# A change to a kernel

A Trainium2 kernel in raw Bass. Each change is traced through the code before it is run; then its result is given, and at the end why.

## The inputs

From the reference program:

~~~python
D_MODEL = 1024
BATCH = 1
SEQ = 128
DEPTH = 2
DEC_BATCH = 1
DEC_SEQ = 512
PAST_LEN = 128
GRID_W = 64
HEAD_DIM = 64
ATT_HEADS = 8
ATT_KV = 2
ATT_GROUP = ATT_HEADS // ATT_KV
WIN_HEADS = 8
WIN_KV = 2
WIN_GROUP = WIN_HEADS // WIN_KV
WINDOW = 128
Q_BLOCK = 128
ML_HEADS = 4
ML_DK = 64
ML_DV = 128
ML_CHUNK = 128
BRANCH_W = 512
N_BRANCH = 3
ROPE_THETA = 10000.0
AXIS_DIM = HEAD_DIM // 2
LN_EPS = 1e-6
RMS_EPS = 1e-6
F32 = jnp.float32
SPLIT_SIZES = (
    ATT_HEADS * HEAD_DIM, ATT_KV * HEAD_DIM, ATT_KV * HEAD_DIM, BRANCH_W,
    ML_HEADS * ML_DK, ML_HEADS * ML_DK, ML_HEADS * ML_DV, ML_HEADS * ML_DV,
    4 * ML_HEADS, BRANCH_W,
    WIN_HEADS * HEAD_DIM, WIN_KV * HEAD_DIM, WIN_KV * HEAD_DIM, BRANCH_W,
    N_BRANCH * D_MODEL,
)
N_IN = sum(SPLIT_SIZES)
kernel_name = 'hybrid_diffusion_prefix_trunk'
_drawn_inputs = setup_inputs
def setup_inputs(seed: int = 0) -> dict:
    key = jax.random.key(seed)
    ks = jax.random.split(key, 21)
    D = D_MODEL
    beta = (8.0 * DEPTH) ** -0.25
    def nrm(k, shape, scale=1.0):
        return jax.random.normal(k, shape, F32) * scale
    gate_bias_base = jnp.array([0.0, 3.0, 0.0, 3.0], F32)[None, :, None]
    return {
        'x_prompt': nrm(ks[0], (BATCH, SEQ, D)),
        'x_sample': nrm(ks[1], (DEC_BATCH, DEC_SEQ, D)),
        'cache_attn_k': nrm(ks[2], (DEC_BATCH, DEPTH, ATT_KV, PAST_LEN, HEAD_DIM)),
        'cache_attn_v': nrm(ks[3], (DEC_BATCH, DEPTH, ATT_KV, PAST_LEN, HEAD_DIM)),
        'cache_win_k': nrm(ks[4], (DEC_BATCH, DEPTH, WIN_KV, PAST_LEN, HEAD_DIM)),
        'cache_win_v': nrm(ks[5], (DEC_BATCH, DEPTH, WIN_KV, PAST_LEN, HEAD_DIM)),
        'state_mlstm_C': nrm(ks[6], (DEC_BATCH, DEPTH, 2, ML_HEADS, ML_DV, ML_DK), 0.1),
        'state_mlstm_n': nrm(ks[7], (DEC_BATCH, DEPTH, 2, ML_HEADS, ML_DK), 0.3),
        'state_mlstm_m': nrm(ks[8], (DEC_BATCH, DEPTH, 2, ML_HEADS)),
        'c': nrm(ks[9], (DEC_BATCH, D)),
        'c_ctx': nrm(ks[10], (D,)),
        'w_mod': nrm(ks[11], (DEPTH, D, 3 * D), 0.5 * D ** -0.5),
        'b_mod': nrm(ks[12], (DEPTH, 3 * D), 0.02),
        'w_in': nrm(ks[13], (DEPTH, D, N_IN), D ** -0.5),
        'qk_gain': 1.0 + nrm(ks[14], (DEPTH, 2, HEAD_DIM), 0.02),
        'sink_logit': nrm(ks[15], (DEPTH, WIN_KV, WIN_GROUP), 0.5),
        'mlstm_gate_bias': gate_bias_base + nrm(ks[16], (DEPTH, 4, ML_HEADS), 0.1),
        'w_branch': nrm(ks[17], (DEPTH, N_BRANCH, BRANCH_W, D), BRANCH_W ** -0.5),
        'w_out': nrm(ks[18], (DEPTH, D, D), beta * D ** -0.5),
        'ln_gain': 1.0 + nrm(ks[19], (DEPTH, D), 0.02),
        'ln_bias': nrm(ks[20], (DEPTH, D), 0.02),
    }
def setup_inputs(seed=0):
    import zlib
    import numpy as np
    out = dict(_drawn_inputs(seed))
    spreads = {}
    factors = {'cache_attn_k': 8.0,
     'cache_attn_v': 8.0,
     'cache_win_k': 8.0,
     'cache_win_v': 8.0,
     'state_mlstm_C': 8.0,
     'state_mlstm_n': 7.556,
     'state_mlstm_m': 7.739,
     'qk_gain': 2.736,
     'sink_logit': 64.0}
    for name, (base, spread) in spreads.items():
        noise = np.random.default_rng([zlib.crc32(name.encode()), seed]).standard_normal(out[name].shape)
        drawn = base * np.exp(spread * noise) if base else spread * noise
        out[name] = jnp.asarray(drawn.astype(out[name].dtype))
    for name, factor in factors.items():
        out[name] = (out[name] * factor).astype(out[name].dtype)
    return out
~~~

## The kernel

This version passes the check below. Parts that the changes do not touch are left out, as marked.

~~~python
from contextlib import ExitStack
import concourse.bass as bass
from concourse import mybir
F32 = mybir.dt.float32
F32R = mybir.dt.float32r
BF16 = mybir.dt.bfloat16
ALU = mybir.AluOpType
ACT = mybir.ActivationFunctionType
AX = mybir.AxisListType
P = 128
DEPTH = 2
D = 1024
KD = D // P
LT = 4
T = LT + 1
TOK = T * P
# ... lines 17 to 22 left out
HALF = 512
SCALE = HD ** -0.5
EPS = 1e-6
ALPHA = (2.0 * DEPTH) ** 0.25
# ... lines 27 to 38 left out
def mlstm_slots():
    slots = [[] for _ in range(4 * T)]
# ... lines 41 to 66 left out
        self.first = {}
# ... lines 68 to 73 left out
        self.by_act = {}
        self.slot = {}
        self.before = {}
        self.holder = {}
        self.turn = 0
    def add(self, layer, key, matrix, blocks, *columns, slots=None, of=None, by_act=False, last=T - 1):
        self.first[layer, key] = len(self.items)
        self.chunk[key] = blocks // 2
        for i, k in enumerate(range(0, blocks, 2)):
            p = len(self.items)
            same = [q for q in range(p) if (self.items[q][0] == "mod") == (matrix == "mod")]
            self.inner.append(sum(q not in self.last for q in same) if matrix != "mod" else len(same))
            self.loaded.append(16 * len(columns) + (self.loaded[p - 3] if p >= 3 else 0))
            if matrix != "mod":
                self.order[p] = len(self.splits)
                self.splits.append(p)
                name = slots[i] if slots else None
                if name is None:
                    name = ("w0", "w1")[self.turn % 2]
                    self.turn += 1
                self.slot[p] = name
                self.before[p] = self.holder.get(name)
                self.holder[name] = p
            if by_act:
                self.by_act[p] = len(self.by_act)
            self.items.append((matrix, layer if of is None else of, k, columns))
        if matrix != "mod":
            self.last[len(self.items) - 1] = (layer, (*key, last))
class PsumPlan:
# ... lines 103 to 109 left out
        key = (self.layer, key)
        before = sorted({self.last[b] for b in banks if self.last[b]})
# ... lines 112 to 116 left out
    def roll(self, key):
        self.take(key, self.rolling % 8)
        self.rolling += 1
# ... lines 120 to 126 left out
KV_SLOTS = ("T1", "T2", "A1", "A2")
# ... lines 128 to 143 left out
    pieces, psum = Pieces(), PsumPlan()
    for l in range(DEPTH):
        psum.layer = l
# ... lines 147 to 155 left out
def plan_layer(l, pieces, psum):
    def add(*a, **k):
        pieces.add(l, *a, **k)
    kv_columns = [(base + NH * HD, 2 * KV * HD) for base in (COL_A, COL_C)]
    if l == 0:
        add(("kv",), "in", KD, *kv_columns)
        add(("A", "q"), "in", KD, (COL_A, HALF))
        for n in range(4):
# ... lines 164 to 170 left out
            if n == 0:
                for t in range(T):
                    psum.take(("kv", t), t)
# ... lines 174 to 180 stand in the diff
                psum.take(("xT", 0), 4, 5)
            psum.take(("kv", t), 6 - 4 * (t % 2))
# ... lines 183 to 185 left out
        psum.rolling = 1
    for br in MERGE_ORDER:
        if br != "B":
            base = COL_A if br == "A" else COL_C
            for name, col in (("q", 0), ("z", NH * HD + 2 * KV * HD)):
# ... lines 191 to 193 left out
                add((br, name), "in", KD, (base + col, HALF), slots=Z_SLOTS if z else None,
                    by_act=z and br == "A", last=3 if z else T - 1)
# ... lines 196 to 256 left out
        for hf in range(2):
# ... lines 258 to 275 left out
            psum.roll_pair(("mT", t))
    for hf in range(2):
# ... lines 278 to 284 stand in the diff
def trunk_kernel(nc, x_prompt, x_sample, cache_attn_k, cache_attn_v, cache_win_k, cache_win_v,
                 state_C, state_n, state_m, c, c_ctx, w_mod, b_mod, w_in, qk_gain, sink_logit,
                 gate_bias, w_branch, w_out, ln_gain, ln_bias, consts,
                 y_prompt, y_sample, new_attn_k, new_attn_v, new_win_k, new_win_v,
                 new_C, new_n, new_m):
    pieces, psum = plan_program()
    NP = len(pieces.items)
    ctx = ExitStack()
    with ctx:
# ... lines 294 to 298 left out
        def fixed(name, shape, dt, size=4):
            n = size
            for s in shape[1:]:
                n *= s
            n += -n % 32
            where = place[0]
            place[0] += n
            return at(name, shape, dt, where)
        def sem(name):
            return ctx.enter_context(nc.semaphore(name))
# ... lines 309 to 316 left out
        gate_bc = fixed("gate_bc", [P, 2, D], F32)
# ... lines 318 to 328 left out
        csil = fixed("csil", [P, KD, 32], F32)
        mrow = fixed("mrow", [P, 2, P], F32)
        bmod = fixed("bmod", [P, P], F32)
        gwraw = fixed("gwraw", [P, KD, 4 * MH], F32)
        gbias = fixed("gbias", [P, 1], F32)
# ... lines 334 to 339 stand in the diff
        stats2 = fixed("stats2", [P, T, 2, 6], F32)
        mv2 = fixed("mv2", [P, T, 2], F32)
        ve2 = fixed("ve2", [P, T], F32)
        rstd2 = fixed("rstd2", [P, T], F32)
# ... lines 344 to 371 left out
        xh = at("xh", [P, T, D], F32, arena)
# ... lines 373 to 379 left out
        slots = {name: at("slot_" + name, [P, 2, 2, HALF], F32R, a) for name, a in (
            ("T1", arena + 23040), ("T2", arena + 33280), ("A1", arena + 56832), ("A2", arena + 65024),
            ("M1", merged_at), ("M2", merged_at + 8192), ("Y1", y_at), ("Y2", y_at + 8192))}
        lnrow = at("lnrow", [P, 2, D], F32, arena + 44544)
        ot = at("ot", [P, 2, HALF], F32, arena + 52736)
# ... lines 385 to 414 left out
        pb = ctx.enter_context(nc.psum_tensor("pb", [P, 8, HALF], F32))
# ... lines 416 to 420 left out
        hi_by_act = sem("hi_by_act")
        split_used = sem("split_used")
        raw_hi = sem("raw_hi")
        mod_in = [sem(f"mod_in{i}") for i in range(16)]
        x_in = [sem(f"x_in{t}") for t in range(T)]
        x1_saved = [sem(f"x1_saved{t}") for t in range(T)]
        c_in, bmod_in, first_in = sem("c_in"), sem("bmod_in"), sem("first_in")
        init_dve, init_act, init_pe, init_pool = sem("init_dve"), sem("init_act"), sem("init_pe"), sem("init_pool")
        out_stored = sem("out_stored")
        def each(name):
            return [sem(f"{name}{l}") for l in range(DEPTH)]
        small_in = each("small_in")
        late_in = each("late_in")
        ln_var = each("ln_var")
        ln_rstd = each("ln_rstd")
        xn_var = each("xn_var")
        xn_rstd = each("xn_rstd")
# ... lines 438 to 441 left out
        xn_ready = each("xn_ready")
        x1_ready = each("x1_ready")
        centred = each("centred")
# ... lines 445 to 450 stand in the diff
        q_hi = each("q_hi")
        q_ready = each("q_ready")
# ... lines 453 to 482 left out
        def use(key, layer=None):
            return psum.use[here[0] if layer is None else layer, key]
        def wait_full(eng, key, layer=None):
            lead, n, _ = use(key, layer)
            eng.wait_ge(bank_full[lead], n)
        def wait_done(eng, key, layer=None):
            lead, n, _ = use(key, layer)
            eng.wait_ge(bank_done[lead], n)
        def bank_of(key):
            return use(key)[0]
        def full(key):
            return bank_full[bank_of(key)], 1
        def done(key):
            return bank_done[bank_of(key)], 1
        def bank(key, second=0):
# ... lines 498 to 501 left out
        def split_of(p):
            name = pieces.slot[p]
            return wsp[:, int(name[1]), :, :, :] if name[0] == "w" else slots[name]
# ... lines 505 to 534 left out
        def tile_cols(t):
            return slice(t * P, (t + 1) * P)
        @block.sync
        def _(sp):
# ... lines 539 to 546 left out
            for l in range(DEPTH):
# ... lines 548 to 619 left out
                for p in range(pieces.first[l, ("kv",)] + (3 if l == 0 else 0),
# ... lines 621 to 625 left out
                    if p == pieces.first[l, ("B", "G", 0)] + 3:
                        for d in range(2):
                            wait_done(sp, ("B", "CX", d))
# ... lines 629 to 634 left out
                    if p == pieces.first[l, ("out", 0)]:
                        sp.wait_ge(hy_ready[l], T)
                        wait_full(sp, ("B", "yT", T - 1))
                        for t in range(T):
                            if l:
                                sp.wait_ge(x1_saved[t], 16)
                            src = (x_prompt, y_prompt)[l][0, :, :] if t == LT else (x_sample, y_sample)[l][0, tile_cols(t), :]
                            sp.dma_start(xh[:, t, :], src).then_inc(late_in[l], 16)
                        for i, a in enumerate((ln_gain, ln_bias)):
                            sp.dma_start(lnrow[:, i, :], a[l:l + 1, :].to_broadcast([P, D])).then_inc(late_in[l], 16)
                    load_piece(p)
                if l + 1 < DEPTH:
                    sp.wait_ge(stored[l], 16 * 10)
# ... lines 648 to 658 stand in the diff
            pool.memset(mcol[:, :], 0.0).then_inc(init_pool, 1)
            pool.memset(gbias[:, :], 0.0).then_inc(init_pool, 1)
# ... lines 661 to 663 left out
            def inv_sqrt(dst, src, var, n, ready):
                pool.wait_ge(var, n)
                pool.tensor_tensor(dst, src, half_neg[:, 0:src.shape[1]], ALU.pow).then_inc(ready, 1)
            def split(p):
# ... lines 668 to 670 left out
                hi, lo = (split_of(p)[:, a, :, 0:width] for a in range(2))
                if p in pieces.by_act:
                    pool.wait_ge(hi_by_act, pieces.by_act[p] + 1)
                else:
                    copies += 1
                    pool.tensor_copy(hi, raw[:, p % 3, :, 0:width]).then_inc(raw_hi, 1)
                    pool.wait_ge(raw_hi, copies)
                for j in range(2):
                    ins = pool.tensor_tensor(lo[:, j, :], raw[:, p % 3, j, 0:width], hi[:, j, :].bitcast(F32), ALU.subtract)
                ins.then_inc(raw_used, 1)
            def chunk(l, *key):
                first = pieces.first[l, key]
                return range(first, first + pieces.chunk[key])
            def of_kv(l):
                inv_sqrt(rmsk[:, :], msk[:, :], k_var[l], 1, k_rstd[l])
            def of_q(l, t):
                inv_sqrt(rms[:, t, :], ms[:, t, :], q_var[l], t + 1, q_rstd[l])
            def of_out(l, t):
                inv_sqrt(rstd[:, t:t + 1], ve[:, t:t + 1], ln_var[l], t + 1, ln_rstd[l])
# ... lines 690 to 696 stand in the diff
            split(q[0])
            split(q[1])
# ... lines 699 to 715 left out
            kv, q, z = chunk(1, "kv"), chunk(1, "A", "q"), chunk(1, "A", "z")
# ... lines 717 to 748 left out
        def _(pe):
# ... lines 750 to 753 left out
            for l in range(DEPTH):
                here[0] = l
                def acquire(key):
                    for lead, n in use(key)[2]:
                        pe.wait_ge(bank_done[lead], n)
# ... lines 759 to 769 left out
                def start_step(n, i):
                    if i == 0:
                        acquire(("mod", n))
                    b = bank_of(("mod", n))
                    pe.wait_ge(mod_in[4 * n + i], 32)
                    for j in range(2):
                        modulation(b, 2 * i + j, stage[4 * n + i][:, j, :])
                    if i == 3:
                        pe.wait_ge(bmod_in, 32)
                        modulation_bias(b, 0, (2 * n, 2 * n + 1, KD + 2 * n, KD + 2 * n + 1)).then_inc(*full(("mod", n)))
                def keep_busy(n):
                    for _ in range(n):
                        pe.matmul(pb[:, 0, 0:P], ident[:, :], ident[:, :], start=True, stop=True)
                def turn_chunk(key, n):
# ... lines 784 to 790 stand in the diff
                    for i, t in steps:
                        p = first + i
# ... lines 793 to 795 left out
                        if i == 0:
                            acquire(keys[t])
                        if i == part[0] and tile_ready:
                            tile_ready(t)
                        dst = pb[:, bank_of(keys[t]), 0:width]
# ... lines 801 to 806 stand in the diff
                                               stop=(i == count - 1 and j == 1 and n == 2))
                        if i == count - 1:
                            mm.then_inc(*full(keys[t]))
                        elif t == T - 1:
# ... lines 811 to 813 left out
                def act_lhs(a, k, t):
                    return act_T[:, a, k, tile_cols(t)]
                def y_lhs(a, k, t):
                    return yT[:, a, k, tile_cols(t)]
                def project(chunk, lhs=act_lhs, **how):
                    product(chunk, lhs, {t: (*chunk, t) for t in range(T)}, **how)
                def transpose_blocks(key, src, n, ready=None):
# ... lines 821 to 824 left out
                    mm.then_inc(*full(key))
                def turn_input(k):
                    acquire(("xT", k))
                    for t in range(LT):
                        mm = pe.transpose(pb[:, bank_of(("xT", k)), tile_cols(t)], xh[:, t, tile_cols(k)], ident[:, :])
                    mm.then_inc(*full(("xT", k)))
                def turn_start(n):
# ... lines 832 to 836 left out
                    for i in range(2):
                        mm = pe.transpose(pb[:, b, tile_cols(2 + i)], xh[:, LT, tile_cols(2 * n + i)], ident[:, :])
# ... lines 839 to 848 stand in the diff
                if l == 0:
                    for i in range(4):
# ... lines 851 to 863 stand in the diff
                    for i in range(4):
                        acquire(("gate", i))
# ... lines 866 to 871 left out
                        mm.then_inc(*full(("gate", i)))
                def late_step(s):
                    chunks = LATE_CHUNKS[l]
                    n, i = divmod(s - MOD_FROM, 4)
                    if 0 <= n < len(chunks):
# ... lines 877 to 885 left out
                        if i == 3:
                            modulation_bias(bank_of(key), ll, range(4 * c, 4 * c + 4)).then_inc(*full(key))
# ... lines 888 to 890 left out
                def attention(br):
# ... lines 892 to 904 left out
                    def gate_path():
                        first, turns = pieces.first[l, (br, "z")], z_turns(l, br)
# ... lines 907 to 935 left out
                    def scores_context():
# ... lines 937 to 939 left out
                        for h in range(NH):
                            kv = h // (NH // KV)
# ... lines 942 to 945 left out
                    def scores(s):
                        h, t = UNITS[s]
                        kv = h // (NH // KV)
# ... lines 949 to 993 left out
                    def values_context():
# ... lines 995 to 997 left out
                        for h in range(NH):
                            kv, r = h // (NH // KV), slice((h % 2) * HD, (h % 2 + 1) * HD)
# ... lines 1000 to 1003 left out
                    def values(v):
                        g, part = v // 4, v % 4
# ... lines 1006 to 1017 left out
                        for i in parts:
                            lo, hi = 0, 2
                            if br == "A":
                                b, place_of = i, SLOT[i]
                            else:
                                b = T if i == T else i + hh
                                place_of = SLOT[b] - hh
                                if b < T:
                                    lo = max(b - 1 - 2 * hh, 0)
                                    hi = min(b + 2 - 2 * hh, 2)
                            for e in range(2):
                                h = 2 * j + e
                                kv, r = h // (NH // KV), slice(e * HD, (e + 1) * HD)
# ... lines 1031 to 1059 left out
                def half(b):
                    return slice(b * HD, (b + 1) * HD)
                def mlstm():
# ... lines 1063 to 1069 stand in the diff
                                mm = pe.matmul(pb[:, bank_of(("B", "gates", i)), 0:cs.stop - cs.start],
                                               gw[:, part, k, :], act_T[:, a, k, cs],
                                               start=(k == 0 and n == 0), stop=(k == KD - 1 and n == 2))
                        mm.then_inc(*full(("B", "gates", i)))
# ... lines 1074 to 1080 left out
                    def columns():
# ... lines 1082 to 1084 left out
                        for t in range(T):
# ... lines 1086 to 1089 left out
                            if t == LT - 1:
                                mm.then_inc(*full(("B", "cols")))
# ... lines 1092 to 1229 left out
                def turn_next(t):
                    pe.wait_ge(xn_ready[here[0]], t + 1)
                    transpose_blocks(("xT", t), lambda i: xn[:, tile_cols(i)], KD)
                def first_turned(i, t):
                    if (l, i, t) == (0, 0, T - 1):
                        here[0] = l + 1
# ... lines 1236 to 1245 stand in the diff
                        if t + 1 < T:
                            turn_next(t + 1)
# ... lines 1248 to 1254 stand in the diff
                src = w_mod[0, 2 * i * P:(2 * i + 2) * P, D:D + 256]
                act.dma_start(stage[i][:, :, 256:HALF], src.rearrange("(k p) n -> p k n", p=P))\
# ... lines 1257 to 1261 left out
            act.mul(csil[:, :, 0:2].rearrange("p k w -> p w k"),
                    pb[:, 7, 0:2 * KD].rearrange("p (w k) -> p w k", w=2), 0.5).then_inc(init_act, 1)
            for l in range(DEPTH):
                here[0] = l
                steps = [0]
                def step(ins):
                    steps[0] += 1
                    ins.then_inc(act_step[l], 1)
                    act.wait_ge(act_step[l], steps[0])
                def hi_piece(p):
                    wait_piece(act, p)
                    act.copy(split_of(p)[:, 0, :, :], raw[:, p % 3, :, :]).then_inc(hi_by_act, 1)
                def of_kv(t):
                    wait_full(act, ("kv", t))
# ... lines 1276 to 1311 left out
                def attention(br):
# ... lines 1313 to 1422 left out
                    def evacuate_PT(s):
# ... lines 1424 to 1433 left out
                        dst = pT[:, g % 2, :, u, :]
# ... lines 1435 to 1472 left out
                def mlstm():
# ... lines 1474 to 1502 left out
                    def decay(m):
# ... lines 1504 to 1508 left out
                        for i in range(LT):
                            t, h = (LT, i) if m < 2 else (i, (m - 2) % MH)
                            dst = emc[:, d, h, :] if m < 2 else em[:, d, h, t, :]
# ... lines 1512 to 1525 left out
                    for c in range(T):
                        t = ORDER[c]
                        for d in range(2):
# ... lines 1529 to 1532 left out
                            for h in range(MH):
                                dst = (hs[:, t, :], t4[:, c % 2, :])[d][:, tile_cols(h)]
# ... lines 1535 to 1558 left out
                if l == 0:
                    q = pieces.first[1, ("A", "q")]
                    def normalised(t):
                        act.wait_ge(x1_ready[0], t + 1)
                        dst = y_prompt[0, :, :] if t == LT else y_sample[0, tile_cols(t), :]
                        act.dma_start(dst, xh[:, t, :]).then_inc(x1_saved[t], 16)
# ... lines 1565 to 1567 left out
                        act.activation(xn[:, :], xh[:, t, :], ACT.Identity, scale=rstd2[:, t:t + 1],
                                       bias=nmr[:, t:t + 1]).then_inc(xn_ready[1], 1)
                    def modulated(t):
                        w = 1 if t == LT else 0
                        wait_full(act, ("xT", t))
                        if t >= 2:
                            act.wait_ge(u_ready[1], t - 1)
                        src = pair(("xT", t), P)
                        for k in range(KD // 2, KD):
                            ins = act.activation(utmp[t % 2][:, k, :], src[:, k, :], ACT.Identity,
                                                 scale=modc[:, KD + k, w:w + 1], bias=modc[:, k, w:w + 1])
                        step(ins)
# ... lines 1580 to 1586 stand in the diff
                    for i in range(1, 4):
                        hi_piece(q + i)
                    of_kv(0)
# ... lines 1590 to 1613 left out
        def _(dve):
            dve.memset(csil[:, :, :].rearrange("p k w -> p (k w)"), 0.0).then_inc(init_dve, 1)
            dve.memset(ones[:, :], 1.0)
            def first_stats(t):
                dve.wait_ge(x_in[t], 16)
# ... lines 1619 to 1626 stand in the diff
            dve.wait_ge(c_in, 48)
            for d in range(2):
                dve.tensor_tensor(own[:, d * MH:(d + 1) * MH], ident[:, ROW0[d]:ROW0[d] + MH],
                                  ident[:, GR_LO + ROW0[d]:GR_LO + ROW0[d] + MH], ALU.add)
            for l in range(DEPTH):
                here[0] = l
                steps = [0]
                def step(ins):
                    steps[0] += 1
                    ins.then_inc(dve_step[l], 1)
                    dve.wait_ge(dve_step[l], steps[0])
# ... lines 1638 to 1644 left out
                def take_columns(key, c):
                    wait_full(dve, key)
                    src = pb[:, bank_of(key), P:2 * P].rearrange("p (q r) -> p q r", r=32)[:, :, 0:2]
                    dst = modc[:, 4 * c:4 * c + 4, :]
                    if c < 2:
                        ins = dve.tensor_copy(dst, src)
                    else:
# ... lines 1652 to 1665 stand in the diff
                        wait_full(dve, ("modT", n))
                        src = pb[:, bank_of(("modT", n)), P:2 * P].rearrange("p (q r) -> p q r", r=32)[:, :, 0:2]
                        dve.tensor_copy(modc[:, 2 * n:2 * n + 2, :], src[:, 0:2, :]).then_inc(modc_ready, 1)
                        dve.tensor_scalar(modc[:, KD + 2 * n:KD + 2 * n + 2, :], src[:, 2:4, :], 1.0, None, ALU.add)\
                            .then_inc(modc_ready, 1)
                        dve.wait_ge(modc_ready, 2 * n + 2)
                    def u_full(k):
                        wait_full(dve, ("xT", k))
                        if k >= 2:
                            dve.wait_ge(u_ready[0], k - 1)
# ... lines 1676 to 1679 left out
                        ins = dve.tensor_scalar(ufull[:, k % 2, HALF:TOK],
                                                pb[:, bank_of(context), tile_cols(2 + k % 2)],
                                                modc[:, KD + k, 1:2], modc[:, k, 1:2], ALU.mult, ALU.add)
                        ins.then_inc(*(done(context) if k % 2 else (u_half[0], 1)))
                    def u_lo(k):
# ... lines 1685 to 1695 stand in the diff
                        u_lo(2 * n)
                        if n == 3:
                            dve.wait_ge(first_in, 2 * 16)
                            dve.tensor_copy(masks[:, 1:5, :], cst[:, :, :])
# ... lines 1700 to 1706 stand in the diff
                    wait_done(dve, ("kv", T - 1))
                    k = kvt[:, :, 0, :].rearrange("p t (v d) -> p t v d", v=KV)
                    rk = rtmp[:, :].rearrange("p (t v d) -> p t v d", t=T, v=KV)
                    step(dve.tensor_tensor(rk, k, k, ALU.mult))
# ... lines 1711 to 1714 left out
                def k_path(br):
                    bi, kv_of = branch(br)
                    wait_done(dve, ("kv", T - 1))
# ... lines 1718 to 1725 left out
                    for v in range(KV):
                        x4, r4 = (x[:, 0:LT, v, :].rearrange("p t (a i) -> p t a i", a=4) for x in (k, rk))
                        s4 = rope[:, 1, :, :].rearrange("p t (a i) -> p t a i", a=4)
                        for a in range(2):
                            ins = dve.tensor_tensor(r4[:, :, a::2, :], x4[:, :, 1 - a::2, :], s4[:, :, a::2, :], ALU.mult)
# ... lines 1731 to 1734 left out
                def k_lo(br):
                    bi, kv_of = branch(br)
                    dve.wait_ge(k_done[here[0]], bi + 1)
                    for t in range(T + 1):
                        dve.wait_ge(k_hi[here[0]], bi * (T + 1) + t + 1)
                        src = (kv_of[:, t, 0, :] if t < T else cached[:, bi, 0, :]).rearrange("p (v d) -> p v d", v=KV)
                        for e in range(2):
                            ins = dve.tensor_tensor(ks[:, t, :, 1, e, :], src, ks[:, t, :, 0, e, :],
# ... lines 1743 to 1754 left out
                def q_path(br, t):
# ... lines 1756 to 1765 left out
                    if t < LT:
# ... lines 1767 to 1772 left out
                        for a in range(2):
                            ins = dve.tensor_tensor(tmp[:, :, a::2, :], x4[:, :, 1 - a::2, :],
# ... lines 1775 to 1786 left out
                def q_gains(layer):
# ... lines 1788 to 1794 left out
                    for a in range(2):
                        ins = dve.tensor_tensor(to[:, :, a::2, :], sn[:, :, a::2, :], g4[:, 1 - a::2, :].unsqueeze(1)
                                                .to_broadcast([P, LT, 2, 16]), ALU.mult)
                    step(ins)
                def attention(br):
# ... lines 1800 to 1884 left out
                    def normalise(s):
                        h, t = UNITS[s]
                        n = len(key_blocks(br, t)) * P
                        o = slice(s % 4, s % 4 + 1)
                        if br == "C":
                            if s == NL - 1:
                                denominator(s)
                            dve.wait_ge(dve_step[l], den_at[s])
                        else:
                            wait_done(dve, (br, "S", s))
                        total = den if br == "C" else lsum
                        step(dve.reciprocal(rden[:, o], total[:, o]))
                        p = pr[:, (s + 2) % 3, 0:n]
                        dve.tensor_scalar(p, p, rden[:, o], None, ALU.mult).then_inc(p_ready[l], 1)
# ... lines 1899 to 1917 left out
                    def y_lo(j):
                        dve.wait_ge(y_hi[l], bi * T + j + 1)
                        cs = slice(0, HALF)
# ... lines 1921 to 1952 left out
                def mlstm():
# ... lines 1954 to 1960 left out
                    for d in range(2):
                        for g in range(2):
                            o = 64 * g + ROW0[d]
                            ins = dve.tensor_tensor(gw[:, 1, :, o:o + MH],
# ... lines 1965 to 1968 left out
                    dve.memset(v1[:, :, :, DV:DV + 1], 1.0)
                    dve.memset(RX[:, :].bitcast(F32), 0.0)
# ... lines 1971 to 1977 stand in the diff
                        dve.tensor_scalar(rf[0:GR, cs], pb[64:64 + GR, b, 0:n], gbias[64:64 + GR, 0:1], None,
                                          ALU.add).then_inc(*done(("B", "gates", i)))
# ... lines 1980 to 2004 left out
                    tiles = lambda row: row[0:GR, :].rearrange("p (t q) -> p t q", t=T)
# ... lines 2006 to 2008 left out
                    for d in range(2):
                        r = slice(ROW0[d], ROW0[d] + MH)
                        g3 = rg[r, :].rearrange("p (t q) -> p t q", t=T)[:, :, (P - 1 if d == 0 else 0)]
                        ins = dve.tensor_tensor(rf[r, :].rearrange("p (t q) -> p t q", t=T),
# ... lines 2013 to 2052 left out
                    def state_update(n):
# ... lines 2054 to 2061 left out
                        for j in range(2):
                            ins = dve.scalar_tensor_tensor(out=CT[:, d, i + 1, j, :], in0=CT[:, d, i, j, :],
# ... lines 2064 to 2141 left out
                for bi, br in enumerate(MERGE_ORDER):
# ... lines 2143 to 2146 left out
                    for hf in range(2):
                        cs = slice(hf * HALF, (hf + 1) * HALF)
                        for t in range(T):
# ... lines 2150 to 2152 left out
                            dst = merged[:, t, cs] if bi == 0 else mt[:, t % 2, :]
# ... lines 2154 to 2172 left out
                def gated(hf, t):
                    key = ("out", hf, t)
                    gated_at[hf, t] = len(gated_at) % 2
                    wait_full(dve, key)
                    dve.tensor_tensor(ot[:, gated_at[hf, t], :], bank(key), gate_bc[:, 1 if t == LT else 0, hf * HALF:(hf + 1) * HALF],
                                      ALU.mult).then_inc(*done(key))
                def added(hf, t):
                    cs = slice(hf * HALF, (hf + 1) * HALF)
                    wait_done(dve, ("out", hf, t))
                    step(dve.scalar_tensor_tensor(out=xh[:, t, cs], in0=xh[:, t, cs], scalar=ALPHA,
                                                  in1=ot[:, gated_at[hf, t], :], op0=ALU.mult, op1=ALU.add))
                    ends[hf, t] = marked(dve.bn_stats(out=stats[:, t, hf, :], in_=xh[:, t, cs]))
                def mean(t):
                    dve.wait_ge(dve_step[l], ends[1, t])
                    step(dve.bn_aggr(out=mv[:, t, :], in_=stats[:, t, :, :].rearrange("p a b -> p (a b)")))
                    dve.tensor_scalar(ve[:, t:t + 1], mv[:, t, 1:2], EPS, None, ALU.add).then_inc(ln_var[l], 1)
                    dve.scalar_tensor_tensor(out=xh[:, t, :], in0=xh[:, t, :], scalar=mv[:, t, 0:1],
                                             in1=lnrow[:, 0, :], op0=ALU.subtract, op1=ALU.mult)\
                        .then_inc(centred[l], 1)
                def scaled(t):
                    dve.wait_ge(ln_rstd[l], t + 1)
                    dve.wait_ge(centred[l], t + 1)
                    dve.scalar_tensor_tensor(out=xh[:, t, :], in0=xh[:, t, :], scalar=rstd[:, t:t + 1],
                                             in1=lnrow[:, 1, :], op0=ALU.mult, op1=ALU.add).then_inc(x1_ready[l], 1)
# ... lines 2197 to 2288 left out
                else:
                    mean(2)
                    scaled(2)
                    gated(0, 3)
                    added(0, 3)
                    gated(1, 3)
# ... lines 2295 to 2306 stand in the diff
    pos = np.arange(LT * P)
    inv = (10000.0 ** (-np.arange(0, axis, 2, dtype=np.float32) / axis)).astype(np.float32)
# ... lines 2309 to 2345 left out
~~~

## The check

Each version is built for the chip and then run in the instruction-level simulator with its race detector on. The run must end, and the outputs must be finite and agree with the reference within bounds. A version can fail by a data race, a semaphore race, a deadlock, NaN or inf, wrong values, a read of memory that it has not written, or a refusal by the build. The simulator fills memory that was never written with NaN and refuses most reads of bytes that still belong to an earlier tile.

## Change 1, to the kernel above

~~~diff
--- before.py
+++ after.py
@@ -174,7 +174,7 @@
         for t in range(T):
             psum.roll(("A", "q", t))
     else:
-        add(("kv",), "in", KD, *kv_columns, slots=KV_SLOTS)
+        add(("kv",), "in", KD, *kv_columns, slots=KV_SLOTS, by_act=True)
         add(("A", "q"), "in", KD, (COL_A, HALF), slots=Q_SLOTS, by_act=True)
         for t in range(T):
             if t == 0:
@@ -278,7 +278,11 @@
         add(("out", hf), "out", KD, (hf * HALF, HALF), slots=OUT_SLOTS[hf])
     for n, (hf, tiles) in enumerate(out_calls(l)):
         for t in tiles:
-            psum.roll(("out", hf, t))
+            if (l, hf, t) == (DEPTH - 1, 1, LT):
+                psum.roll(("out", 1, LT, 0))
+                psum.roll(("out", 1, LT, 1))
+            else:
+                psum.roll(("out", hf, t))
         if n == 0:
             for t in (3, 4):
                 psum.roll_pair(("mT", t))
@@ -334,6 +338,7 @@
         mcol = fixed("mcol", [P, 8], F32)
         half_neg = fixed("half_neg", [P, 16], F32)
         stats = fixed("stats", [P, T, 2, 6], F32)
+        stats4 = fixed("stats4", [P, 4, 6], F32)
         mv = fixed("mv", [P, T, 2], F32)
         ve = fixed("ve", [P, T], F32)
         rstd = fixed("rstd", [P, T], F32)
@@ -445,6 +450,7 @@
         u_hi = each("u_hi")
         u_half = each("u_half")
         modc_ready = sem("modc_ready")
+        first_stat = sem("first_stat")
         u_ready = each("u_ready")
         k_done = each("k_done")
         pre_done = each("pre_done")
@@ -648,11 +654,15 @@
                     load_small(l + 1)
             for t in range(T):
                 sp.wait_ge(x1_ready[DEPTH - 1], t + 1)
-                dst = y_prompt[0, :, :] if t == LT else y_sample[0, tile_cols(t), :]
-                sp.dma_start(dst, xh[:, t, :]).then_inc(out_stored, 16)
+                if t < LT:
+                    sp.dma_start(y_sample[0, tile_cols(t), :], xh[:, t, :]).then_inc(out_stored, 16)
+                else:
+                    sp.dma_start(y_prompt[0, :, 0:HALF], xh[:, t, 0:HALF]).then_inc(out_stored, 16)
+            sp.wait_ge(x1_ready[DEPTH - 1], T + 1)
+            sp.dma_start(y_prompt[0, :, HALF:D], xh[:, LT, HALF:D]).then_inc(out_stored, 16)
             for l in range(DEPTH):
                 sp.wait_ge(stored[l], 16 * 10)
-            sp.wait_ge(out_stored, 16 * T)
+            sp.wait_ge(out_stored, 16 * (T + 1))
         @block.gpsimd
         def _(pool):
             pool.memset(half_neg[:, :], -0.5).then_inc(init_pool, 1)
@@ -690,7 +700,8 @@
             def of_next(l, t):
                 inv_sqrt(rstd2[:, t:t + 1], ve2[:, t:t + 1], xn_var[l], t + 1, xn_rstd[l])
             here[0] = 0
-            inv_sqrt(rstd2[:, :], ve2[:, :], xn_var[0], 1, xn_rstd[0])
+            inv_sqrt(rstd2[:, 0:LT], ve2[:, 0:LT], xn_var[0], 1, xn_rstd[0])
+            inv_sqrt(rstd2[:, LT:T], ve2[:, LT:T], xn_var[0], 2, xn_rstd[0])
             for p in chunk(0, "kv"):
                 split(p)
             q = chunk(0, "A", "q")
@@ -784,7 +795,7 @@
                     acquire(key)
                     pe.transpose(pb[:, bank_of(key), P:2 * P], mrow[:, n % 2, :], ident[:, :]).then_inc(*full(key))
                 def product(chunk, lhs, keys, width=HALF, tiles=range(T), part=None, by_tile=False, tile_ready=None,
-                            after=None):
+                            block_ready=None, after=None):
                     first, count = pieces.first[here[0], chunk], pieces.chunk[chunk]
                     part = range(count) if part is None else part
                     steps = [(i, t) for t in tiles for i in part] if by_tile else [(i, t) for i in part for t in tiles]
@@ -801,6 +812,8 @@
                         w = split_of(p)
                         for j in range(2):
                             k = 2 * i + j
+                            if block_ready and t == tiles[0]:
+                                block_ready(k)
                             for n, (a, wa) in enumerate(((0, 0), (0, 1), (1, 0))):
                                 mm = pe.matmul(dst, lhs(a, k, t), w[:, wa, j, 0:width],
                                                start=(k == 0 and n == 0),
@@ -839,10 +852,10 @@
                     mm.then_inc(*full(key))
                 def next_quarter(n, t):
                     if n < 3 and t == 0:
-                        for i in range(4):
+                        for i in range(1 if n == 0 else 0, 4):
                             start_step(n + 1, i)
                     elif n < 3 and t == 1:
-                        pe.wait_ge(xn_ready[0], (2 if n == 0 else 3) * T)
+                        pe.wait_ge(xn_ready[0], (n + 2) * T)
                         turn_input(2 * n + 2)
                         turn_input(2 * n + 3)
                         turn_start(n + 1)
@@ -851,13 +864,16 @@
                         start_step(0, i)
                         if i == 0:
                             keep_busy(6)
-                    pe.wait_ge(xn_ready[0], T)
-                    turn_input(0)
-                    turn_input(1)
+                        elif i == 1:
+                            pe.wait_ge(xn_ready[0], T)
+                            turn_input(0)
+                            turn_input(1)
                     turn_start(0)
                     keep_busy(12)
+                    start_step(1, 0)
+                    keep_busy(12)
                     for n in range(4):
-                        project(("kv",), part=(n,), tile_ready=lambda t: pe.wait_ge(u_ready[0], 2 * n + 2),
+                        project(("kv",), part=(n,), block_ready=lambda k: pe.wait_ge(u_ready[0], k + 1),
                                 after=next_quarter)
                     project(("A", "q"))
                 def gates():
@@ -1063,7 +1079,7 @@
                     w = DV + 1
                     project(("B", "qk"))
                     pe.wait_ge(gw_ready[l], 1)
-                    for i, cs in enumerate((slice(0, HALF), slice(HALF, TOK))):
+                    for i, cs in enumerate((slice(0, TOK // 2), slice(TOK // 2, TOK))):
                         acquire(("B", "gates", i))
                         for k in range(KD):
                             for n, (a, part) in enumerate(((0, 0), (0, 1), (1, 0))):
@@ -1236,10 +1252,24 @@
                         turn_next(0)
                         here[0] = l
                 calls = out_calls(l)
+                if l + 1 == DEPTH:
+                    calls = calls[:-1]
                 for n, (hf, tiles) in enumerate(calls):
                     project(("out", hf), tiles=tiles, tile_ready=(lambda t: wait_done(pe, ("mT", t))) if hf == 0 else None,
                             after=others_turned if n == 0 else first_turned if n == len(calls) - 1 else None)
-                if l + 1 < DEPTH:
+                if l + 1 == DEPTH:
+                    first = pieces.first[l, ("out", 1)]
+                    for part in range(2):
+                        key = ("out", 1, LT, part)
+                        acquire(key)
+                        for k in range(KD):
+                            w = split_of(first + k // 2)
+                            for n, (a, wa) in enumerate(((0, 0), (0, 1), (1, 0))):
+                                mm = pe.matmul(pb[:, bank_of(key), 0:256], act_lhs(a, k, LT),
+                                               w[:, wa, k % 2, part * 256:(part + 1) * 256],
+                                               start=(k == 0 and n == 0), stop=(k == KD - 1 and n == 2))
+                        mm.then_inc(*full(key))
+                else:
                     here[0] = l + 1
                     for t in range(T):
                         project(("kv",), tiles=(t,), by_tile=True, tile_ready=lambda t: pe.wait_ge(u_ready[1], t + 1))
@@ -1248,7 +1278,7 @@
                         project(("A", "q"), tiles=(t,), by_tile=True)
         @block.scalar
         def _(act):
-            for t in (3, 4, 2):
+            for t in (3, 2, LT):
                 src = x_prompt[0, :, :] if t == LT else x_sample[0, tile_cols(t), :]
                 act.dma_start(xh[:, t, :], src).then_inc(x_in[t], 16)
             for i in range(4):
@@ -1580,7 +1610,12 @@
                         act.wait_ge(u_half[1], t + 1)
                         act.copy(act_T[:, 0, :, tile_cols(t)], utmp[t % 2][:, :, :]).then_inc(*done(("xT", t)))
                     here[0] = 1
+                    kv = pieces.first[1, ("kv",)]
+                    hi_piece(kv)
+                    hi_piece(kv + 1)
                     normalised(0)
+                    hi_piece(kv + 2)
+                    hi_piece(kv + 3)
                     hi_piece(q)
                     modulated(0)
                     normalised(1)
@@ -1619,8 +1654,9 @@
                 for i in range(2):
                     ins = dve.bn_stats(out=stats2[:, t, i, :], in_=xh[:, t, i * HALF:(i + 1) * HALF])
                 return ins
-            for t in (3, 0, 4, 1):
-                first_stats(t)
+            for t in (3, 0, 2, 1):
+                ins = first_stats(t)
+            ins.then_inc(first_stat, 1)
             dve.wait_ge(init_act, 1)
             dve.scalar_tensor_tensor(out=crow[:, 2, :], in0=crow[:, 1, :], scalar=1.0, in1=crow[:, 0, :],
                                      op0=ALU.add, op1=ALU.mult).then_inc(init_dve, 1)
@@ -1652,14 +1688,20 @@
                         ins = dve.tensor_scalar(dst, src, 1.0, None, ALU.add)
                     ins.then_inc(*done(key))
                 if l == 0:
-                    step(first_stats(2))
-                    for t in range(T):
-                        ins = dve.bn_aggr(out=mv2[:, t, :], in_=stats2[:, t, :, :].rearrange("p a b -> p (a b)"))
-                    step(ins)
-                    dve.tensor_scalar(ve2[:, :], mv2[:, :, 1], EPS, None, ALU.add).then_inc(xn_var[0], 1)
-                    dve.wait_ge(xn_rstd[0], 1)
-                    def normalise(lo, hi):
+                    def variance(lo, hi):
+                        for t in range(lo, hi):
+                            ins = dve.bn_aggr(out=mv2[:, t, :], in_=stats2[:, t, :, :].rearrange("p a b -> p (a b)"))
+                        step(ins)
+                        dve.tensor_scalar(ve2[:, lo:hi], mv2[:, lo:hi, 1], EPS, None, ALU.add).then_inc(xn_var[0], 1)
+                    dve.wait_ge(first_stat, 1)
+                    variance(0, LT)
+                    step(first_stats(LT))
+                    variance(LT, T)
+                    def normalise(n):
+                        lo, hi = n * 256, (n + 1) * 256
                         for t in range(T):
+                            if n == 0 and t in (0, LT):
+                                dve.wait_ge(xn_rstd[0], 1 if t == 0 else 2)
                             dve.tensor_scalar(xh[:, t, lo:hi], xh[:, t, lo:hi], mv2[:, t, 0:1], rstd2[:, t:t + 1],
                                               ALU.subtract, ALU.mult).then_inc(xn_ready[0], 1)
                     def start_columns(n):
@@ -1685,11 +1727,11 @@
                         dve.wait_ge(u_hi[0], k + 1)
                         dve.tensor_tensor(act_T[:, 1, k, :], ufull[:, k % 2, :], act_T[:, 0, k, :].bitcast(F32), ALU.subtract)\
                             .then_inc(u_ready[0], 1)
-                    normalise(0, 256)
+                    normalise(0)
                     for n in range(4):
                         take_row(("mod", n), n)
-                        if n == 0:
-                            normalise(256, HALF)
+                        if n in (1, 2):
+                            normalise(n + 1)
                         start_columns(n)
                         u_full(2 * n)
                         u_full(2 * n + 1)
@@ -1700,7 +1742,7 @@
                             dve.tensor_copy(masks[:, 0, :], ident[:, :])
                         u_lo(2 * n + 1)
                         if n == 0:
-                            normalise(HALF, D)
+                            normalise(1)
                 def branch(br):
                     return (0, kvt) if br == "A" else (1, kv2)
                 def k_squares():
@@ -1971,7 +2013,7 @@
                     dve.memset(R1X[:, :].bitcast(F32), 0.0)
                     dve.memset(rb[0:GR, :], 0.0)
                     step(dve.memset(rg[0:GR, :], 0.0))
-                    for i, cs in enumerate((slice(0, HALF), slice(HALF, TOK))):
+                    for i, cs in enumerate((slice(0, TOK // 2), slice(TOK // 2, TOK))):
                         wait_full(dve, ("B", "gates", i))
                         b, n = bank_of(("B", "gates", i)), cs.stop - cs.start
                         dve.tensor_scalar(rw[0:GR, cs], pb[0:GR, b, 0:n], gbias[0:GR, 0:1], None, ALU.add)
@@ -2295,12 +2337,35 @@
                     added(1, 3)
                     mean(3)
                     scaled(3)
-                    gated(0, 4)
-                    added(0, 4)
-                    gated(1, 4)
-                    added(1, 4)
-                    mean(4)
-                    scaled(4)
+                    gated(0, LT)
+                    wait_done(dve, ("out", 0, LT))
+                    step(dve.scalar_tensor_tensor(out=xh[:, LT, 0:HALF], in0=xh[:, LT, 0:HALF], scalar=ALPHA,
+                                                  in1=ot[:, 0, :], op0=ALU.mult, op1=ALU.add))
+                    for i in range(2):
+                        dve.bn_stats(out=stats4[:, i, :], in_=xh[:, LT, i * 256:(i + 1) * 256])
+                    for part in range(2):
+                        key = ("out", 1, LT, part)
+                        here_cs = slice(part * 256, (part + 1) * 256)
+                        cs = slice(HALF + part * 256, HALF + (part + 1) * 256)
+                        wait_full(dve, key)
+                        dve.tensor_tensor(ot[:, 1, here_cs], pb[:, bank_of(key), 0:256], gate_bc[:, 1, cs], ALU.mult)\
+                            .then_inc(*done(key))
+                        wait_done(dve, key)
+                        step(dve.scalar_tensor_tensor(out=xh[:, LT, cs], in0=xh[:, LT, cs], scalar=ALPHA,
+                                                      in1=ot[:, 1, here_cs], op0=ALU.mult, op1=ALU.add))
+                        ins = dve.bn_stats(out=stats4[:, 2 + part, :], in_=xh[:, LT, cs])
+                    step(ins)
+                    step(dve.bn_aggr(out=mv[:, LT, :], in_=stats4[:, :, :].rearrange("p a b -> p (a b)")))
+                    dve.tensor_scalar(ve[:, LT:LT + 1], mv[:, LT, 1:2], EPS, None, ALU.add).then_inc(ln_var[l], 1)
+                    dve.scalar_tensor_tensor(out=xh[:, LT, :], in0=xh[:, LT, :], scalar=mv[:, LT, 0:1],
+                                             in1=lnrow[:, 0, :], op0=ALU.subtract, op1=ALU.mult)\
+                        .then_inc(centred[l], 1)
+                    dve.wait_ge(ln_rstd[l], LT + 1)
+                    dve.wait_ge(centred[l], LT + 1)
+                    for hf in range(2):
+                        cs = slice(hf * HALF, (hf + 1) * HALF)
+                        dve.scalar_tensor_tensor(out=xh[:, LT, cs], in0=xh[:, LT, cs], scalar=rstd[:, LT:LT + 1],
+                                                 in1=lnrow[:, 1, cs], op0=ALU.mult, op1=ALU.add).then_inc(x1_ready[l], 1)
 def shape_constants():
     import numpy as np
     grid_w, axis = 64, HD // 2
~~~

### Trace

1. The hunks in order.
 - Plan: layer 1 `kv` pieces become `by_act` (KV_SLOTS T1, T2, A1, A2).
 - Plan: `("out",1,LT)` of layer 1 becomes two rolled keys with suffixes 0 and 1.
 - `stats4` [P,4,6] F32 and semaphore `first_stat` are new.
 - SP: the prompt store becomes two halves; `out_stored` reaches 16*6.
 - Pool: layer 0 `rstd2` is computed in two parts.
 - PE: `block_ready` replaces `tile_ready` in the first kv product; `turn_input(0/1)` and `start_step(1,0)` move earlier; the `xn_ready[0]` wait is `(n+2)*T`.
 - PE and DVE: the gates split at column 320.
 - PE: the last out call is hand-written.
 - ACT: x loads go 3, 2, LT; four `hi_piece(kv+i)` are added.
 - DVE: stats order, `variance`, quarter `normalise`, and the final prompt tile.

2. First statistics. DVE runs tiles 3, 0, 2, 1, each behind `x_in[t]`; the last `bn_stats` increments `first_stat`. `variance(0, LT)` follows `wait_ge(first_stat, 1)`, so all four `stats2` rows are complete, DVE being strict FIFO. `step(first_stats(LT))` is waited before `variance(LT, T)`. `xn_var[0]` goes 1, 2; Pool waits 1, then 2, and gives `xn_rstd[0]` 1, 2. Does `normalise(0)` use an unwritten `rstd2`? Tile 0 waits 1, tiles 1 to 3 inherit it, and tile LT waits 2. `mv2` was covered by a stepped `bn_aggr`. The slices [P,4] and [P,1] match `half_neg[:, 0:src.shape[1]]`. Closed.

3. Quarter counts. Each `normalise(n)` adds 5 to `xn_ready[0]` and covers columns 256n to 256n+255, blocks 2n and 2n+1. PE waits 5 before blocks 0, 1. At n=0 it waits 10 for blocks 2, 3; DVE issues `normalise(1)` after `u_lo(1)`. At n=1 it waits 15 for blocks 4, 5; DVE issues `normalise(2)` after `take_row(("mod",1))`. At n=2 it waits 20 for blocks 6, 7, from `normalise(3)`. Each column range is written before its transpose reads it.

4. Can this cycle? DVE in n=1 first needs `mod 1` full. PE issues steps (1,1) to (1,3) in `next_quarter(0, 0)`, after the kv part 0 matmuls of tile 0, which need `u_ready[0]` 2. That was reached before `normalise(1)`. Then PE waits 10, turns blocks 2, 3 and runs `turn_start(1)`, which `start_columns(1)` needs. For n=2, `take_row(mod 2)` needs steps issued at kv part 1, tile 0, which need `u_ready` 4, from DVE's n=1 trip. `normalise(3)` comes straight after and lets PE pass 20 in part 2, tile 1. No cycle.

5. `start_step(1, 0)` is early, and `next_quarter` starts at `1 if n == 0 else 0`, so step (1,0) runs once and steps 1 to 3 follow: four in all, the bias last with full. `keep_busy` writes bank 0, planned for `("kv",0)`; kv takes banks 0 to 4 while `mod 1` must survive beside open kv groups. Does acquiring `mod 1` early hang? Its predecessor, if it has one, would likely be something consumed from banks already filled by `turn_input(0/1)` or `turn_start(0)`, whose release by DVE or ACT needs no later PE work. The plan lines for these banks are left out.

6. `turn_input(0/1)` now run before `start_step(0,2)` and (0,3). If an xT bank were the `mod 0` bank, `acquire` would wait for a release that needs `mod 0` full. The printed lines do not give those banks; the printed code shows no such sharing. This is a residual risk, not a finding.

7. `block_ready`: steps run i outer, t inner. At t=0, j=0 waits 2i+1 and j=1 waits 2i+2; tiles 1 to 4 follow in PE order. `u_lo(k)` increments once per k and itself waits `u_hi` k+1, so both halves of `act_T` are written. `range(T)[0]` is 0. Closed.

8. Gates: TOK is 640, so both slices are 320 wide, 1280 bytes in one 2 KiB bank. PE and DVE use the same slices, and `n = cs.stop - cs.start` follows. 320 + 320 covers 640.

9. kv by ACT. Index order in `by_act` is plan order: layer 0 A z, then layer 1 kv, q, z. ACT issues kv, kv+1, kv+2, kv+3, q, q+1 and so on: the same order, so `hi_by_act >= by_act[p]+1` names the right piece. Pool reads `hi` only after it and increments `raw_used` after `lo`, so the raw ring stays guarded for ACT's read too.

10. Can Pool and ACT block each other? `normalised(0)` needs `x1_ready[0]` 1, hence Pool's `of_out(0,0)`; ACT does kv and kv+1 before it, kv+2 and kv+3 after. If Pool split kv[2] ahead of `of_out(0,0)` it would hang. Pool's order after `kv, q, z = chunk(...)` is left out. Likewise, are slots T1 to A2 free when ACT writes `hi`, for T1 and T2 before any `x1_ready` wait? The guards in `wait_piece` and ACT's preceding lines are left out. T1 (arena+23040) clears `xh`, which ends at arena+20480, and A1 (56832) begins just where `ot` ends (52736+4096). `lnrow` at 44544 to 52736 lies beyond T2's end, 41472. No printed live buffer is hit.

11. Final PE block. `calls[:-1]` drops one call; DVE takes LT last, which agrees with that call being `(1, (LT,))`, though `out_calls` is left out. Each half acquires its own key, runs k 0 to 7 with start at k=0, n=0, and increments full. Weights `first + k//2`, half `k % 2` match `product`; earlier hf=1 tiles waited for those pieces, and mT LT was waited in hf=0. The omitted `split_used` increments have no later holder of those slots to feed. `first_turned` acts on layer 0 only.

12. Final DVE block. Eight earlier `gated` entries make `gated(0, LT)` use `ot` 0, matching `ot[:, 0, :]`; index 1 was last read by a stepped add. Each part waits full, multiplies, waits done, adds, steps. The four `bn_stats` of 256 columns write all `stats4` rows; FIFO and the final `step(ins)` cover them before `bn_aggr`. Equal counts give the right mean and variance. `ln_var[1]` and `centred[1]` reach 5, as Pool and DVE expect.

13. Stores: `x1_ready[1]` ends at 6. SP waits 5 for columns 0:512 and 6 for 512:1024, and 6 stores give 96, the value waited. The second DVE half writes other columns than the first store reads. `stats4` adds 96 bytes; the growth is small.

14. Weighing: every printed count closes. The riskiest new access is ACT's early `hi_piece(kv)` into T1 beside Pool's unseen order; in print it is covered by matching `by_act` order and by `hi_by_act` before `lo`. Should it fail, a hang comes first, a race on the slots second. The forecast is a pass.

Verdict before the run: it passes the check (chance of passing: 74 in 100).

### Result

The version passed the check. It also gave the right result on a Trainium2 chip.

## Why change 1 passed

A near version failed with a data race:

~~~text
RaceCondition: Single-core race (core 0)
READ(stats2_77) without proper synchronization with prior op WRITE(stats2_77) which is DVE instruction #5, but this READ is only synchronized with DVE instructions through #0.
Prior Instruction I-13048 : DVE BNStats wait:S[x_in0]>=16 out=[dt.float32@stats2_77_set:[[60, 128], [1, 6]]] in=[dt.float32@xh_108_set:[[5120, 128], [1, 512]]] 
Current Instruction I-13061 : DVE BNStatsAggregate out=[dt.float32@mv2_78_set:[[10, 128], [1, 2]]] in=[dt.float32@stats2_77_set:[[60, 128], [1, 12]]] 
~~~

From that version to this one:

~~~diff
--- before.py
+++ after.py
@@ -451,4 +451,5 @@
         u_half = each("u_half")
         modc_ready = sem("modc_ready")
+        first_stat = sem("first_stat")
         u_ready = each("u_ready")
         k_done = each("k_done")
@@ -1655,5 +1656,6 @@
                 return ins
             for t in (3, 0, 2, 1):
-                first_stats(t)
+                ins = first_stats(t)
+            ins.then_inc(first_stat, 1)
             dve.wait_ge(init_act, 1)
             dve.scalar_tensor_tensor(out=crow[:, 2, :], in0=crow[:, 1, :], scalar=1.0, in1=crow[:, 0, :],
@@ -1692,4 +1694,5 @@
                         step(ins)
                         dve.tensor_scalar(ve2[:, lo:hi], mv2[:, lo:hi, 1], EPS, None, ALU.add).then_inc(xn_var[0], 1)
+                    dve.wait_ge(first_stat, 1)
                     variance(0, LT)
                     step(first_stats(LT))
~~~

The easiest place to break is the new `variance(0, LT)`, whose `bn_aggr` calls read the `stats2` rows that earlier `bn_stats` calls on the same engine wrote. In the passing kernel, `step(first_stats(2))` stood before the aggregates: its wait on a later DVE completion covered the earlier rows too. The change puts tile 2 in the first loop and aggregates at once, so that wait is gone. `ins.then_inc(first_stat, 1)` on the last `bn_stats` and `dve.wait_ge(first_stat, 1)` before `variance(0, LT)` replace it.

The near version lacks exactly the semaphore, increment and wait. Its message names `BNStats` #5, waiting on `x_in0`, against a `BNStatsAggregate` on `stats2`. The wait on `x_in0` that it carries is the one `first_stats(0)` issues, so it is a write for tile 0, whose row is the first one aggregated. The read was ordered only through #0.

The rule comes from the message, and the Trainium skill's VectorE page agrees: the DRAIN after every DVE op does not make a same-engine read-after-write safe, so a semaphore is wanted here. One increment on the last of four tiles is enough since the page on PSUM gives VectorE's queue as strict FIFO. Tile LT has its own `step(first_stats(LT))`.

The trace in hindsight. The forecast was right. Step 2 decided it: it named the increment on the last `bn_stats` and the `wait_ge(first_stat, 1)` before `variance(0, LT)`, though it did not say that the old `step(first_stats(2))` had done this work. Recounted: waits of 10, 15 and 20 on `xn_ready[0]`, 320 gate columns or 1280 bytes, 96 bytes of `stats4`, six stores giving 96. Steps 5 and 6 rested on left-out bank plans, step 5 partly on a guess about the predecessor of `mod 1`; step 10 rested on Pool's unseen order and `wait_piece`, step 11 on `out_calls`. The pass settles those doubts for this version, and the chip run gave the right result.

To carry over. When a change moves a stepped VectorE instruction away from in front of a reader, list every earlier write on that engine that its wait also covered, and find the wait or explicit drain that now stands between them and the reader.
